# A change to a kernel

A Trainium2 kernel in raw Bass for eight cores. Each change is traced through the code before it is run; then its result is given, and at the end why.

## The inputs

From the reference program:

~~~python
D_MODEL = 1024
BATCH = 1
SEQ = 512
DEPTH = 1
N_MEM = 256
EPS = 1e-6
ATTN_HEADS = 8
ATTN_KV_HEADS = 2
ATTN_HEAD_DIM = 64
WINDOW = 128
ATTN_BLOCK = 128
REL_BUCKETS = 32
REL_MAX_DIST = 128
DN_HEADS = 8
DN_KEY_DIM = 64
DN_VALUE_DIM = 64
DN_CONV = 5
DN_CHUNK = 64
MEM_HEADS = 4
MEM_HEAD_DIM = 128
D_FF = 2816
FFN_CONV = 3
N_BRANCH = 3
ATTN_Q = ATTN_HEADS * ATTN_HEAD_DIM
ATTN_KV = ATTN_KV_HEADS * ATTN_HEAD_DIM
DN_QK = DN_HEADS * DN_KEY_DIM
DN_V = DN_HEADS * DN_VALUE_DIM
MEM_Q = MEM_HEADS * MEM_HEAD_DIM
IN_SPLITS = (ATTN_Q, ATTN_KV, ATTN_KV, DN_QK, DN_QK, DN_V, DN_V, 2 * DN_HEADS, 2 * DN_HEADS, MEM_Q, N_BRANCH * D_MODEL)
D_IN = sum(IN_SPLITS)
kernel_name = "hybrid_gated_swa_deltanet_memory_encoder"
_drawn_inputs = setup_inputs
def setup_inputs(seed: int = 0) -> dict:
    key = jax.random.key(seed)
    ks = jax.random.split(key, 26)
    f32 = jnp.float32
    L = DEPTH
    def nrm(k, shape, scale):
        return jax.random.normal(k, shape, f32) * scale
    def gain(k, shape):
        return 1.0 + 0.05 * jax.random.normal(k, shape, f32)
    dt = jnp.exp(jax.random.uniform(ks[9], (L, 2, DN_HEADS), f32, math.log(1e-3), math.log(1e-1)))
    return {
        "x": nrm(ks[0], (BATCH, SEQ, D_MODEL), 1.0),
        "mem": nrm(ks[1], (BATCH, N_MEM, D_MODEL), 1.0),
        "rel_bias_table": nrm(ks[2], (REL_BUCKETS, ATTN_HEADS), 0.5),
        "norm_mix_g": gain(ks[3], (L, D_MODEL)),
        "w_in": nrm(ks[4], (L, D_MODEL, D_IN), D_MODEL ** -0.5),
        "attn_q_norm_g": gain(ks[5], (L, ATTN_HEAD_DIM)),
        "attn_k_norm_g": gain(ks[6], (L, ATTN_HEAD_DIM)),
        "attn_sink": nrm(ks[7], (L, ATTN_HEADS), 1.0),
        "dn_conv_w": nrm(ks[8], (L, DN_CONV, 2 * DN_QK + DN_V), DN_CONV ** -0.5),
        "dn_a_log": jnp.log(jax.random.uniform(ks[10], (L, 2, DN_HEADS), f32, 1.0, 16.0)),
        "dn_dt_bias": dt + jnp.log(-jnp.expm1(-dt)),
        "dn_out_norm_g": gain(ks[11], (L, DN_VALUE_DIM)),
        "mem_norm_g": gain(ks[12], (L, D_MODEL)),
        "mem_w_kv": nrm(ks[13], (L, D_MODEL, 2 * MEM_Q), D_MODEL ** -0.5),
        "mem_q_norm_g": gain(ks[14], (L, MEM_HEAD_DIM)),
        "mem_k_norm_g": gain(ks[15], (L, MEM_HEAD_DIM)),
        "w_br_attn": nrm(ks[16], (L, ATTN_Q, D_MODEL), ATTN_Q ** -0.5),
        "w_br_dn": nrm(ks[17], (L, DN_V, D_MODEL), DN_V ** -0.5),
        "w_br_mem": nrm(ks[18], (L, MEM_Q, D_MODEL), MEM_Q ** -0.5),
        "w_out": nrm(ks[19], (L, D_MODEL, D_MODEL), D_MODEL ** -0.5),
        "norm_ffn_g": gain(ks[20], (L, D_MODEL)),
        "ffn_w_up": nrm(ks[21], (L, D_MODEL, 2 * D_FF), D_MODEL ** -0.5),
        "ffn_conv_w": nrm(ks[22], (L, FFN_CONV, 2 * D_FF), FFN_CONV ** -0.5),
        "ffn_conv_b": nrm(ks[23], (L, 2 * D_FF), 0.01),
        "ffn_w_down": nrm(ks[24], (L, D_FF, D_MODEL), D_FF ** -0.5),
    }
def setup_inputs(seed=0):
    import zlib
    import numpy as np
    out = dict(_drawn_inputs(seed))
    spreads = {}
    factors = {'attn_q_norm_g': 8.0,
     'attn_k_norm_g': 8.0,
     'attn_sink': 8.0,
     'dn_out_norm_g': 15.179,
     'mem_norm_g': 8.0,
     'mem_q_norm_g': 8.0,
     'mem_k_norm_g': 8.0,
     'ffn_conv_b': 30.087,
     'rel_bias_table': 8.0,
     'norm_ffn_g': 6.062}
    for name, (base, spread) in spreads.items():
        noise = np.random.default_rng([zlib.crc32(name.encode()), seed]).standard_normal(out[name].shape)
        drawn = base * np.exp(spread * noise) if base else spread * noise
        out[name] = __import__('jax').numpy.asarray(drawn.astype(out[name].dtype))
    for name, factor in factors.items():
        out[name] = (out[name] * factor).astype(out[name].dtype)
    return out
~~~

## The kernel

This version passes the check below. Parts that the changes do not touch are left out, as marked.

~~~python
import numpy as np
import concourse.bass as bass
from concourse import mybir
from contextlib import ExitStack
CORES = 8
D, SEQ, P = 1024, 512, 128
KT = D // P
N_MEM = 256
MT = N_MEM // P
D_FF = 2816
EPS = 1e-6
AH, AKV, AD = 8, 2, 64
WINDOW, BUCKETS, MAX_DIST = 128, 32, 128
DH, DK = 8, 64
TAPS, CHUNK = 5, 64
# ... lines 16 to 25 left out
HB = 4
LEVELS = 6
# ... lines 28 to 59 left out
    before = [(OWN * j - 1, 0) for j in range(core)]
# ... lines 61 to 68 left out
    same = half[:, None] == half[None, :]
# ... lines 70 to 76 left out
    upto, after, incl, strict = [], [], [], []
    use = np.zeros((2, P, SLOTS))
# ... lines 79 to 117 left out
    at = 0
# ... lines 119 to 131 left out
    kind = key[0]
# ... lines 133 to 138 left out
    if kind in ("aq", "mq", "z"):
# ... lines 140 to 219 left out
    for k, st in enumerate([("state0",)] + [("chain", k) for k in range(1, OTHERS)]):
# ... lines 221 to 225 left out
    for st in lane:
# ... lines 227 to 247 left out
G_FIRST, D_FIRST, U_FIRST, NTH, UNITS, LAST_USE, UNIT_DONE = {}, {}, {}, {}, [], [], []
G_AT, D_AT, USED_AT = 0, 0, 0
for PLACE, STEP in enumerate(ORDER):
    NTH[STEP] = sum(o[0] == STEP[0] for o in ORDER[:PLACE])
    D_FIRST[STEP] = D_AT
# ... lines 253 to 277 left out
        slot, before, nth = queue.pop(0)
# ... lines 279 to 288 left out
RAW_PLACE = ring_places(RAW_N, *zip(RAW_SINCE, RAW_MORE))
# ... lines 290 to 292 left out
for NUMBER, (_, BEFORE, _) in RAW_PLACE.items():
# ... lines 294 to 302 left out
for NUMBER, (_, BEFORE, _) in HI_PLACE.items():
# ... lines 304 to 314 left out
def encoder_layer(nc, W, out, stop=None):
# ... lines 316 to 321 left out
    with ctx:
# ... lines 323 to 330 left out
        def after(name, shape, dt=F):
            return place(name, shape, at_end[0], dt)
        def signal(name):
            return ctx.enter_context(nc.semaphore(name))
# ... lines 335 to 396 left out
        nm = after("nm", [P, 4, 2, HB, CHUNK])
        yx = after("yx", [P, 4, 2, HB, CHUNK])
        wx = after("wx", [P, 4, HB, CHUNK])
# ... lines 400 to 433 left out
        here = at_end[0]
# ... lines 435 to 461 left out
        def const(name, rows=slice(0, P), cols=None):
            c0, n = CONST_COLS[name]
            lo, hi = (0, n) if cols is None else cols
            return cst[rows, c0 + lo:c0 + hi]
        def slot_mask(name, s):
            w = P if name in ("upto", "after") else CHUNK
            return const(name, cols=(w * s, w * s + w))
        def pair_mask(l):
            return const("pairs", cols=(CHUNK * l, CHUNK * l + CHUNK))
        def param(name, i=0, n=1, rows=slice(0, P)):
            return par[rows, PARAM_COLS[name] + i:PARAM_COLS[name] + i + n]
        g_full, d_full = signal("g_full"), signal("d_full")
        g_free = [signal(f"g_free{i}") for i in range(G_N)]
        d_free = [signal(f"d_free{i}") for i in range(D_N)]
        raw_loaded = [signal(f"raw_loaded{i}") for i in range(RAW_N + sum(RAW_MORE))]
        hi_made, lo_made, unit_used = signal("hi_made"), signal("lo_made"), signal("unit_used")
        act_step, dve_step, pool_step, pe_step = (signal(n) for n in ("act_step", "dve_step", "pool_step", "pe_step"))
        x_in = [signal(f"x_in{t}") for t in range(XT)]
        ident_in, gmix_in, params_in, consts_in, mem_in, gmem_in, ba_in, table_in, bias_out, bias_in, xo_in, gffn_in, stored = (signal(n) for n in (
            "ident_in", "gmix_in", "params_in", "consts_in", "mem_in", "gmem_in", "ba_in", "table_in", "bias_out", "bias_in", "xo_in", "gffn_in", "stored"))
        table_ready, ss_made, var_made, sqrt_made, x_scaled, m_scaled, part_hi, hown_made = (signal(n) for n in (
            "table_ready", "ss_made", "var_made", "sqrt_made", "x_scaled", "m_scaled", "part_hi", "hown_made"))
        hkey_made = signal("hkey_made")
        tap_made, dn_silu, ba_rounded, ba_split, sp_made, softplus_made, beta_made, slots_made = (signal(n) for n in (
            "tap_made", "dn_silu", "ba_rounded", "ba_split", "sp_made", "softplus_made", "beta_made", "slots_made"))
        dn_inverse, dn_scaled, a_scaled, mk_scaled, mq_scaled, bias_masked, keys_scaled, keys_squared = (signal(n) for n in (
            "dn_inverse", "dn_scaled", "a_scaled", "mk_scaled", "mq_scaled", "bias_masked", "keys_scaled", "keys_squared"))
        attn_max, attn_exp, attn_scaled, mem_max, mem_scaled = (signal(n) for n in ("attn_max", "attn_exp", "attn_scaled", "mem_max", "mem_scaled"))
        h2_made = signal("h2_made")
        b_made, em_made, nm_made, kk_made, egl_made, state_made = (signal(n) for n in ("b_made", "em_made", "nm_made", "kk_made", "egl_made", "state_made"))
        vn_made, o_added, o_scaled, m_summed, m_merged, x2_scaled, x2_rooted = (signal(n) for n in (
            "vn_made", "o_added", "o_scaled", "m_summed", "m_merged", "x2_scaled", "x2_rooted"))
        ua_made, conv_made, silu_made, glu_made, y2_in, pads_zero, out_made = (signal(n) for n in (
            "ua_made", "conv_made", "silu_made", "glu_made", "y2_in", "pads_zero", "out_made"))
        SIG = {"g_full": g_full, "unit_used": unit_used}
        ROOTS = {st: i for i, st in enumerate(st for st in ORDER if st[0] in ("xn", "mxn", "dnnorm", "anorm", "mqnorm", "osum", "x2norm") or st == ("mknorm", 1))}
        ROOT_SS = {st: i for i, st in enumerate(st for st in ORDER if st[0] in ("xn", "mxn"))}
        HI_AT, hi_count = {}, 0
        for st in ORDER:
            if st[0] in ("x", "mx"):
                HI_AT[st] = hi_count
                hi_count += 2
            elif st[0] in ("attn_o", "mout", "h2T"):
                HI_AT[st] = hi_count
                hi_count += 1
        def heads(ap):
            return ap.rearrange("p (h d) -> p h d", d=64)
        def unit_no(s, hb):
# ... lines 510 to 515 stand in the diff
            return st == pieces(*st[1])[-1]
        def in_ring(place_, *areas):
            for area in areas:
                if place_ < area.shape[1]:
                    return area[:, place_, :]
                place_ -= area.shape[1]
        def raw_of(u):
# ... lines 523 to 529 left out
        def wait_for_unit(engine, u):
            slot, _, nth = RAW_PLACE[u]
# ... lines 532 to 541 left out
        def runs_of(src, first, step, n):
            v = src[:, first:first + CHUNK]
            return bass.AP(tensor=v.tensor, offset=v.offset, ap=[v.ap[0], [step, n], [1, CHUNK]])
        def compact(dst, first, n):
            return dst[:, P + CHUNK * (first - 1):P + CHUNK * (first - 1 + n)].rearrange("p (j n) -> p j n", j=n)
        def decay_of(kind, s, hb, rows=slice(0, P)):
            return e_in[rows, kind, s, HB * hb:HB * hb + HB]
        block = ctx.enter_context(nc.Block())
        @block.sync
        def _(sync):
            ident = CONST_COLS["upto"][0]
            sync.dma_start(xt[:, 0, :], W["xs"][0]).then_inc(x_in[0], 16)
            sync.dma_start(g_mix[:], W["norm_mix_g"].to_broadcast([P, D])).then_inc(gmix_in, 16)
# ... lines 555 to 558 left out
            def load_unit(u):
                slot, before, _ = RAW_PLACE[u]
# ... lines 561 to 578 left out
            sync.dma_start(g_mem[:], W["mem_norm_g"].to_broadcast([P, D])).then_inc(gmem_in, 16)
            seen = 0
            for st in order:
# ... lines 582 to 590 left out
                if st == ("oT",):
                    sync.wait_ge(o_scaled, 1)
                    sync.dma_start(xo[:], W["xs"][0, HALO:HALO + T, :]).then_inc(xo_in, 16)
                    sync.dma_start(g_ffn[:], W["norm_ffn_g"].to_broadcast([T, D])).then_inc(gffn_in, 16)
# ... lines 595 to 602 left out
                        done += 1
            if stop is None:
                sync.wait_ge(out_made, 1)
                for h in range(2):
                    sync.dma_start(out[:, 512 * h:512 * h + 512], y2[OWN * h:OWN * h + OWN, :]).then_inc(stored, 16)
                sync.wait_ge(stored, 32)
        @block.tensor
        def _(pe):
            mm = nc.tensor.matmul
            steps = [0]
            def tiles_apart(ins):
                steps[0] += 1
                ins.then_inc(pe_step, 1)
                pe.wait_ge(pe_step, steps[0])
            def d_claim(f):
                if f >= D_N:
                    pe.wait_ge(d_free[f % D_N], f // D_N)
                return db[f % D_N]
            def g_claim(f):
                if f >= G_N:
                    pe.wait_ge(g_free[f % G_N], f // G_N)
                return gb[f % G_N]
            def evacuated(f):
                pe.wait_ge(d_free[f % D_N], f // D_N + 1)
            def keep_clock(bank):
                for _ in range(KEEP_CLOCK.get(st[0], 0)):
                    mm(bank[0:T, :], hown_hi[:, 0, 0:T], hown_hi[:, 0:8, 0:64], start=True, stop=True)
            def transposes(f, sources, perm, rows):
                bank = d_claim(f)
                keep_clock(bank)
                for i, src in enumerate(sources):
                    last = nc.tensor.transpose(bank[:, i * rows:(i + 1) * rows], src, perm)
                last.then_inc(d_full, 1)
            ident66 = const("ident", slice(0, T), (0, T))
            exchange = const("exchange", slice(0, T))
            def down_tiles(bank, w, kt, first, final):
                for h in range(2):
                    for q in range(0, OWN, 32):
                        last = mm(bank[OWN * h + q:OWN * h + q + 32, :], act_[:, kt, q:q + 32], w[:, 512 * h:512 * h + 512], start=first, stop=final)
                return last
            def product_piece(key, i, part_):
# ... lines 644 to 647 left out
                if kind == "bap":
                    pe.wait_ge(ba_split, 1)
                    for k in range(KT):
                        for n, (w, x_) in enumerate(((ba_hi, hT_hi), (ba_hi, hT_lo), (ba_lo, hT_hi))):
                            for b in range(2):
                                last = mm(banks[b][0:4 * DH, 0:BANK_W], w[:, k, :], x_[:, k, b * BANK_W:(b + 1) * BANK_W],
# ... lines 654 to 657 left out
                _, k0, nk, _ = units[i]
                if kind == "down":
                    slot, _, nth = RAW_PLACE[u]
# ... lines 661 to 663 left out
                if u in WHOLE:
                    slot, _, nth = RAW_PLACE[u]
# ... lines 666 to 679 left out
                for k in range(nk):
                    kt = k0 + k
                    for n in range(3):
# ... lines 683 to 708 left out
                        for b in range(f_count):
                            last = mm(banks[b][0:rows, :], src, w[:, k, 512 * b:512 * b + 512], start=start, stop=stop)
# ... lines 711 to 714 left out
            def ready_for(key):
                kind = key[0]
                if kind in ("dn", "dq", "bap", "akv"):
                    if key == ("dn", 0):
                        evacuated(D_FIRST[("x", XT - 1)])
                        evacuated(D_FIRST[("x", XT - 1)] + 1)
                    if kind == "akv":
                        pe.wait_ge(hkey_made, 1)
                elif kind == "mkv":
                    evacuated(D_FIRST[("mx", MT - 1)])
                    evacuated(D_FIRST[("mx", MT - 1)] + 1)
                elif kind in ("aq", "mq", "z", "gate"):
                    pe.wait_ge(hown_made, 1)
                elif kind == "by":
                    evacuated((D_FIRST[("attn_o", 1)], D_FIRST[("mout",)], D_FIRST[("oT",)])[key[1]])
            def decs(s, hb):
                f, u, b = D_FIRST[st], of_nth(st), unit_no(s, hb)
                bank = d_claim(f)
                keep_clock(bank)
                pe.wait_ge(b_made, u + 1)
                mm(bank[:, 0:HB * CHUNK], slot_mask("after", s), dec[:, b, 0].rearrange("p h c -> p (h c)"), start=True, stop=True).then_inc(d_full, 1)
            def dec_(s, hb):
                f, t = D_FIRST[st], slot_tile(s)
                banks = [d_claim(f + p) for p in range(2)]
                if of_nth(st) == 0:
                    for i in range(5):
                        evacuated(D_FIRST[("kT",)] + i)
                if s < 2:
                    evacuated(D_FIRST[("qT",)])
                for pair in range(2):
                    for with_q in range(2 if s < 2 else 1):
                        for hf in range(2):
                            chunk = slice(CHUNK * hf, CHUNK * hf + CHUNK)
                            for p in range(2):
                                r, c = slice(64 * p, 64 * p + 64), 2 * hb + pair
# ... lines 750 to 779 stand in the diff
                bank = d_claim(f)
                keep_clock(bank)
                evacuated(f_level(s, hb, LEVELS - 1))
                if of_nth(st) == 0:
                    for i in range(TILES):
                        evacuated(D_FIRST[("nat", 1, i)])
                pe.wait_ge(kk_made, of_nth(st) + 1)
                if s >= 2:
                    for i in range(HB):
                        for part in range(2):
                            for hf in range(2):
                                r = slice(64 * hf, 64 * hf + 64)
                                h = HB * hb + i
                                rhs = kk[r, b, 0, i, :] if part else dn_nat[r, TILES + t, h * 64:h * 64 + 64]
                                last = mm(bank[r, i * 128 + 64 * part:i * 128 + 64 * part + 64], yx[r, b, 0, i, :], rhs, start=True, stop=True)
                    last.then_inc(d_full, 1)
                    return
                for hf in range(2):
                    r = slice(64 * hf, 64 * hf + 64)
                    for i in range(HB):
                        h = HB * hb + i
                        mm(bank[r, i * CHUNK:(i + 1) * CHUNK], yx[r, b, 0, i, :], dn_nat[r, TILES + t, h * 64:h * 64 + 64], start=True, stop=True)
                        j = (1, 3, 0, 2)[i]
                        q = slice(64 * (j % 2), 64 * (j % 2) + 64)
                        o = 256 + (hf * 2 + j // 2) * 64
                        last = mm(bank[q, o:o + 64], kk[r, b, 0, j, :], yx[r, b, 0, j, :], start=True, stop=True)
                    if hf == 0:
                        tiles_apart(last)
                last.then_inc(d_full, 1)
            def mn(s, hb):
                f, b = D_FIRST[st], unit_no(s, hb)
                banks = [d_claim(f + hf) for hf in range(2)]
                evacuated(D_FIRST[("uw", s, hb)])
                u_w = nm[:, b].rearrange("p a h c -> p (a h c)").rearrange("p (h c) -> p h c", h=HB)
                for pair in range(2):
                    for part in range(2):
                        for hf in range(2):
                            r = slice(64 * hf, 64 * hf + 64)
# ... lines 818 to 821 left out
                last.then_inc(d_full, 2)
            def chain(k):
                f = D_FIRST[st]
                for d in range(2):
# ... lines 826 to 835 left out
                    last.then_inc(d_full, 1)
            def scanv(s, hb):
# ... lines 838 to 857 left out
                last.then_inc(d_full, 1)
            def scans(s, hb):
                f, b = D_FIRST[st], unit_no(s, hb)
                bank = d_claim(f)
                pe.wait_ge(vn_made, of_nth(st) + 1)
                if s:
# ... lines 864 to 867 left out
                    last.then_inc(d_full, 1)
# ... lines 869 to 879 left out
                last.then_inc(d_full, 1)
            pe.wait_ge(ident_in, 16)
            for st in order:
# ... lines 883 to 900 left out
                elif kind == "bias_a":
# ... lines 902 to 905 left out
                    mm(bank[0:AH, 0:BIAS_N], btab[0:BUCKETS + 1, :], const("pick", slice(0, BUCKETS + 1)), start=True, stop=True).then_inc(d_full, 1)
                elif kind == "baT":
# ... lines 908 to 914 left out
                    last.then_inc(d_full, 1)
                elif kind == "gates_b":
# ... lines 917 to 929 left out
                    last.then_inc(d_full, 1)
# ... lines 931 to 945 left out
                elif kind == "aT":
                    pe.wait_ge(a_scaled, 1)
                    transposes(f, [aq_n[0:T, t * P:(t + 1) * P] for t in range(4)], exchange, T)
                    for g in range(AKV):
# ... lines 950 to 954 left out
                        last.then_inc(d_full, 1)
                elif kind == "attn_s":
# ... lines 957 to 959 left out
                    for i in range(4):
# ... lines 961 to 963 left out
                        mm(bank[0:T, 0:KEYS], aqT[r, h // 2, :], akT[r, g, :], start=True, stop=True).then_inc(d_full, 1)
                elif kind == "attn_p":
                    pe.wait_ge(attn_scaled, a[0] + 1)
                    for kg, (c0, n) in enumerate(KEY_GROUPS):
# ... lines 968 to 971 left out
                        last.then_inc(d_full, 1)
                elif kind == "attn_o":
# ... lines 974 to 976 left out
                    for kg in range(3):
                        evacuated(D_FIRST[("attn_p", g)] + kg)
                    for p in range(2):
                        for kg, (c0, n) in enumerate(KEY_GROUPS):
                            last = mm(bank[64 * p:64 * p + 64, 0:2 * T].rearrange("p (i q) -> p i q", i=2), akv_n[0:n, kg, ATTN_KV + 64 * g:ATTN_KV + 64 * g + 64],
                                      pT[0:n, kg, p::2, :], start=(kg == 0), stop=(kg == 2))
                    last.then_inc(d_full, 1)
                elif kind == "mkT":
                    pe.wait_ge(mk_scaled, 1)
                    for j in range(2):
                        transposes(f + j, [mkn[:, m, (2 * j + i) * P:(2 * j + i + 1) * P] for i in range(2) for m in range(MT)], const("ident"), P)
# ... lines 988 to 990 left out
                elif kind == "mscore":
                    evacuated(D_FIRST[("mqT",)])
                    for j in range(2):
                        evacuated(D_FIRST[("mkT",)] + j)
                    for j in range(2):
                        bank = d_claim(f + j)
                        for i in range(2):
                            h = 2 * j + i
                            last = mm(bank[0:T, i * N_MEM:(i + 1) * N_MEM], mqT[:, h, :], mkT[:, h, :], start=True, stop=True)
                        last.then_inc(d_full, 1)
# ... lines 1001 to 1004 left out
                elif kind == "mout":
                    bank = d_claim(f)
                    keep_clock(bank)
                    for m in range(MT):
                        evacuated(D_FIRST[("mtrans",)] + m)
                    for h in range(MH):
                        for m in range(MT):
                            last = mm(bank[:, h * T:(h + 1) * T], mv[:, m, h * P:(h + 1) * P], mpT[:, m, h, :], start=(m == 0), stop=(m == MT - 1))
                    last.then_inc(d_full, 1)
                elif kind == "decs":
                    decs(*a)
# ... lines 1016 to 1024 stand in the diff
                    mn(*a)
                elif kind == "chain":
                    chain(*a)
                elif kind == "scanv":
                    scanv(*a)
                elif kind == "scans":
                    scans(*a)
# ... lines 1032 to 1035 left out
                elif kind == "oT":
                    bank = d_claim(f)
                    for c in range(4):
                        pe.wait_ge(o_scaled, c // 2 + 1)
                        last = nc.tensor.transpose(bank[:, c * P:(c + 1) * P], o_nat[:, c * P:(c + 1) * P], const("ident"))
                    last.then_inc(d_full, 1)
# ... lines 1042 to 1054 left out
        def _(act):
            steps = [0]
            copy, activation = nc.scalar.copy, nc.scalar.activation
# ... lines 1058 to 1061 left out
            def splits(place_):
                for u in SPLITS[place_]:
# ... lines 1064 to 1066 left out
                    copy(hi_of(u), raw_of(u)).then_inc(hi_made, 1)
            def filled(f):
                act.wait_ge(d_full, f + 1)
                return db[f % D_N]
# ... lines 1071 to 1076 left out
            def free(ins, f):
                ins.then_inc(d_free[f % D_N], 1)
# ... lines 1079 to 1094 left out
            def product_out(key):
# ... lines 1096 to 1131 left out
                elif kind == "gate":
                    _, b, h = key
# ... lines 1134 to 1146 left out
                elif kind == "up":
                    if key[1] >= 2:
                        act.wait_ge(d_full, D_FIRST[("upT", key[1] - 2)] + 1)
# ... lines 1150 to 1152 left out
            for place_, st in enumerate(order):
# ... lines 1154 to 1167 left out
                elif kind == "x":
                    for j in range(2):
                        src = filled(f + j)[:, :].rearrange("p (k n) -> p k n", k=4)[:, :, 0:X_N[a[0]]]
                        copy(hT_hi[:, 4 * j:4 * j + 4, X_COL[a[0]]:X_COL[a[0]] + X_N[a[0]]], src).then_inc(part_hi, 1)
                elif kind == "mx":
                    for j in range(2):
                        src = filled(f + j)[:, :].rearrange("p (k n) -> p k n", k=4)
                        copy(memT_hi[:, 4 * j:4 * j + 4, P * a[0]:P * a[0] + P], src).then_inc(part_hi, 1)
                elif kind == "bias_a":
                    free(copy(bT[0:AH, :], filled(f)[0:AH, 0:BIAS_N]), f)
                    act.wait_ge(ba_in, 16)
                    copy(ba_hi[:], w_ba[:]).then_inc(ba_rounded, 1)
# ... lines 1180 to 1207 left out
                elif kind == "kT":
                    for c in range(4):
                        free(copy(kT[:, c, 1:TILES, :], filled(f + c)[:, :].rearrange("p (t n) -> p t n", n=P)), f + c)
                    free(copy(kT[:, :, 0, :], filled(f + 4)[:, :].rearrange("p (c n) -> p c n", n=P)), f + 4)
                elif kind == "qT":
                    free(copy(qT[:], filled(f)[:, :].rearrange("p (c n) -> p c n", n=P)), f)
                elif kind == "aT":
                    free(activation(aqT[:], filled(f)[:, 0:4 * T].rearrange("p (c n) -> p c n", n=T), ACT.Identity, scale=param("aq")), f)
                    for g in range(AKV):
                        free(activation(akT[:, g, :], filled(f + 1 + g)[:, 0:KEYS], ACT.Identity, scale=param("ak")), f + 1 + g)
# ... lines 1218 to 1224 left out
                elif kind == "attn_p":
                    for kg, (c0, n) in enumerate(KEY_GROUPS):
                        free(copy(pT[0:n, kg].rearrange("p i q -> p (i q)"), filled(f + kg)[0:n, 0:4 * T]), f + kg)
                elif kind == "attn_o":
                    g = a[0]
                    copy(y_hi[:, 0, 2 * g:2 * g + 2, :], filled(f)[:, 0:2 * T].rearrange("p (i q) -> p i q", i=2)).then_inc(part_hi, 1)
                elif kind == "mkT":
                    for j in range(2):
                        free(activation(mkT[:, 2 * j:2 * j + 2, :], filled(f + j)[:, :].rearrange("p (h m) -> p h m", h=2), ACT.Identity, scale=param("mk")), f + j)
                elif kind == "mqT":
                    free(activation(mqT[:], filled(f)[:, 0:4 * T].rearrange("p (c n) -> p c n", n=T), ACT.Identity, scale=param("mq")), f)
                elif kind == "mscore":
                    act.wait_ge(mem_max, 1)
                    for j in range(2):
# ... lines 1239 to 1242 left out
                        free(ins, f + j)
                elif kind == "mtrans":
                    for m in range(MT):
                        free(copy(mpT[:, m].rearrange("p h q -> p (h q)"), filled(f + m)[:, 0:4 * T]), f + m)
                elif kind == "mout":
                    copy(y_hi[:, 1], filled(f)[:, 0:4 * T].rearrange("p (c q) -> p c q", q=T)).then_inc(part_hi, 1)
                elif kind == "decs":
# ... lines 1250 to 1257 stand in the diff
                    k4 = slice(4 * a[0], 4 * a[0] + 4)
                    free(nc.scalar.mul(m_[:, k4, :], filled(f)[:, 0:4 * T].rearrange("p (c q) -> p c q", q=T), 0.5), f)
                elif kind == "h2T":
                    k4 = slice(4 * a[0], 4 * a[0] + 4)
                    copy(h2_hi[:, k4, :], filled(f)[:, 0:4 * T].rearrange("p (c q) -> p c q", q=T)).then_inc(part_hi, 1)
                elif kind == "upT":
                    c = a[0]
# ... lines 1265 to 1278 left out
        def _(dve):
# ... lines 1280 to 1285 left out
            def splits(place_):
                for u in SPLITS[place_]:
# ... lines 1288 to 1290 left out
                    v.tensor_tensor(lo_of(u), raw_of(u), hi_of(u).bitcast(F), ALU.subtract).then_inc(lo_made, 1)
            def filled(f):
                dve.wait_ge(d_full, f + 1)
                return db[f % D_N]
# ... lines 1295 to 1297 left out
            def evacuated(f):
                dve.wait_ge(d_free[f % D_N], f // D_N + 1)
            def g_evacuated(f):
                dve.wait_ge(g_free[f % G_N], f // G_N + 1)
            def free(ins, f):
                ins.then_inc(d_free[f % D_N], 1)
# ... lines 1304 to 1329 left out
            def product_out(key):
# ... lines 1331 to 1343 left out
                elif kind == "by":
                    _, b, h = key
# ... lines 1346 to 1373 left out
            for place_, st in enumerate(order):
# ... lines 1375 to 1404 left out
                elif kind == "bias_a":
                    dve.wait_ge(ba_rounded, 1)
                    v.tensor_tensor(ba_lo[:], w_ba[:], ba_hi[:].bitcast(F), ALU.subtract).then_inc(ba_split, 1)
# ... lines 1408 to 1412 left out
                elif kind == "gates_a":
                    dve.wait_ge(softplus_made, 1)
                    link(v.scalar_tensor_tensor(sp[:, 0], sp[:, 0], 0.0, sp[:, 1], ALU.max, ALU.add))
                    v.scalar_tensor_tensor(sp[:, 0], sp[:, 0], -1.0, ealog[:].unsqueeze(1).to_broadcast([P, TILES, 16]), ALU.mult, ALU.mult).then_inc(sp_made, 1)
# ... lines 1417 to 1486 left out
                elif kind == "attn_s":
# ... lines 1488 to 1490 left out
                    else:
                        dve.wait_ge(d_full, D_FIRST[("attn_p", 0)] + 3)
# ... lines 1493 to 1510 left out
                elif kind == "attn_o":
                    g = a[0]
                    at = (slice(None), 0, slice(2 * g, 2 * g + 2), slice(None))
                    free(low_part(y_lo[at], filled(f)[:, 0:2 * T].rearrange("p (i q) -> p i q", i=2), y_hi[at], HI_AT[st]), f)
# ... lines 1515 to 1520 left out
                elif kind == "mscale":
                    f = D_FIRST[("mscore",)]
                    evacuated(f + 1)
# ... lines 1524 to 1527 left out
                elif kind == "mout":
                    free(low_part(y_lo[:, 1], filled(f)[:, 0:4 * T].rearrange("p (c q) -> p c q", q=T), y_hi[:, 1], HI_AT[st]), f)
                elif kind == "dec":
                    s, hb = a
                    b = unit_no(s, hb)
                    banks = [filled(f + p) for p in range(2)]
                    dve.wait_ge(em_made, of_nth(st) + 1)
                    for p in range(2):
                        if s < 2:
                            v.tensor_tensor(at_[:, b, p::2], heads(banks[p][:, 256:384]), dec[:, b, 0, p::2], ALU.mult)
                        free(v.tensor_tensor(nn[:, b, p::2], heads(banks[p][:, 0:128]), dec[:, b, 1, p::2], ALU.mult), f + p)
# ... lines 1539 to 1556 stand in the diff
                    bank = filled(f)
                    flat = nm[:, b].rearrange("p a h c -> p (a h c)")
                    beta = b_slot[:, s, HB * hb:HB * hb + HB]
                    if s >= 2:
                        free(v.tensor_tensor(flat.rearrange("p (h c) -> p h c", h=HB), bank[:, :].rearrange("p (h c) -> p h c", h=HB), wide(beta, 128), ALU.mult), f)
                    else:
                        v.tensor_tensor(nm[:, b, 0], heads(bank[:, 0:256]), wide(beta), ALU.mult)
                        free(v.tensor_copy(flat[:, 256:512], bank[:, 256:512]), f)
                elif kind == "mn":
                    s, hb = a
                    b = unit_no(s, hb)
                    banks = [filled(f + h)[:, 0:256].rearrange("p (i m c) -> p i m c", i=2, m=2) for h in range(2)]
                    dve.wait_ge(egl_made, of_nth(st) + 1)
                    for h in range(2):
                        dst = MN[:, 2 * (s - 2) + h, 2 * hb:2 * hb + 2]
                        v.tensor_tensor(dst[:, :, 0, :], nn[:, b, 2 * h:2 * h + 2, :], banks[h][:, :, 0, :], ALU.subtract)
                        free(v.tensor_copy(dst[:, :, 1, :], banks[h][:, :, 1, :]), f + h)
                elif kind == "state0":
                    for s in range(2, SLOTS):
                        for hb in range(2):
                            for h in range(2):
                                evacuated(D_FIRST[("mn", s, hb)] + h)
                    for d in range(2):
                        j = 0 if d == 0 else OTHERS - 1
                        ins = v.tensor_scalar(S[:, d], MN[:, j, :, 1, :], const("chain", cols=(OTHERS * d + j, OTHERS * d + j + 1)), None, ALU.mult)
                    ins.then_inc(state_made, 1)
                elif kind == "chain":
                    for d in range(2):
                        j = a[0] if d == 0 else OTHERS - 1 - a[0]
                        mask = const("chain", cols=(OTHERS * d + j, OTHERS * d + j + 1))
                        bank = filled(f + d)[:, 0:256].rearrange("p (i c) -> p i c", i=4)
                        free(v.scalar_tensor_tensor(S[:, d], MN[:, j, :, 1, :], mask, bank, ALU.mult, ALU.add), f + d)
                elif kind == "scanv":
                    s, hb = a
                    b = unit_no(s, hb)
                    bank = filled(f)
                    beta = b_slot[:, s, HB * hb:HB * hb + HB]
                    evacuated(D_FIRST[("uw", s, hb)])
                    link(v.tensor_tensor(vn[:, hb], heads(bank[:, 0:256]), wide(beta), ALU.mult))
                    v.tensor_tensor(vn[:, hb], nm[:, b, 0], vn[:, hb], ALU.subtract).then_inc(vn_made, 1)
# ... lines 1597 to 1599 left out
                elif kind == "scans":
# ... lines 1601 to 1612 left out
                    for d in range(2):
                        hf = s if d == 0 else 1 - s
# ... lines 1615 to 1620 left out
                elif kind == "osum":
                    inverse_root(st_o[:], DK)
                    for hb in range(2):
                        x3 = heads(o_nat[:, 256 * hb:256 * hb + 256])
                        v.tensor_tensor(x3, x3, wide(st_o[:, HB * hb:HB * hb + HB]), ALU.mult).then_inc(o_scaled, 1)
# ... lines 1626 to 1635 left out
                elif kind == "x2norm":
# ... lines 1637 to 1639 left out
                    v.tensor_tensor(st_x[0:T, 8:9], st_x[0:T, 8:9], const("valid", slice(0, T)), ALU.mult).then_inc(x2_rooted, 1)
# ... lines 1641 to 1661 left out
        def _(pool):
# ... lines 1663 to 1687 left out
            for place_, st in enumerate(order):
# ... lines 1689 to 1730 left out
                elif kind == "decs":
# ... lines 1732 to 1734 left out
                    if n == 0:
# ... lines 1736 to 1738 left out
                        pool.wait_ge(d_full, fk + 1)
                    elif n >= 4:
                        pool.wait_ge(d_full, D_FIRST[("mn",) + divmod(n - 4 + 4, 2)] + 2)
# ... lines 1742 to 1749 left out
                elif kind == "levw":
# ... lines 1751 to 1758 left out
                    if l >= 2:
                        pool.wait_ge(d_full, D_FIRST[("levw", s, hb, l - 2)] + 1)
                    say(g_.tensor_tensor(nm[:, b, l % 2], nn[:, b], four(pair_mask(l)), ALU.mult), nm_made)
                    if l == LEVELS - 1:
# ... lines 1763 to 1766 left out
                        if s >= 2:
                            eye = const("ident64").unsqueeze(1).to_broadcast([P, HB, CHUNK])
                            egl = e_gl[:, s, :, 2 * hb:2 * hb + 2]
                            for h in range(2):
                                ins = g_.tensor_tensor(nn[:, b, 2 * h:2 * h + 2, :], const("ident64").unsqueeze(1).to_broadcast([P, 2, CHUNK]), wide(egl[:, h, :]), ALU.mult)
# ... lines 1772 to 1828 left out
~~~

## The check

Each version is built for the chip and then run in the instruction-level simulator with its race detector on. The run must end, and the outputs must be finite and agree with the reference within bounds. A version can fail by a data race, a semaphore race, a deadlock, NaN or inf, wrong values, a read of memory that it has not written, or a refusal by the build. The simulator fills memory that was never written with NaN and refuses most reads of bytes that still belong to an earlier tile. The race detector takes semaphore waits and drains, with what follows from them, as order. Queue order serves between TensorE's matmuls and transposes, except in the row-tile case below; on another engine it does not order a compute instruction's write after an earlier compute instruction's read, whatever the distance. It also counts as data races, when nothing orders them, two engines on one PSUM bank and 32-partition quadrant, reads included; two matmuls from different row tiles of one tiling mode into one bank and quadrant; and two Pool instructions in which different Q7 cores both read or both write the same 16 partitions, the cores being counted from each operand's start partition. A wait on an engine's compute instruction covers its earlier compute instructions. Most reads of SBUF or PSUM bytes last written under another tensor's name are refused, padding included.

## Change 1, to the kernel above

~~~diff
--- before.py
+++ after.py
@@ -510,6 +510,7 @@
             return 2 * (s % 2) + hb
         def of_nth(st):
             return NTH[st]
+        ROW_HALVES = [(slice(0, 64), slice(64, 128)), (slice(64, 128), slice(0, 64))]
         def f_level(s, hb, l):
             return D_FIRST[("levy" if l else "levw", s, hb, l)]
         def last_piece(st):
@@ -750,30 +751,54 @@
                                 keys, o = kT[r, c, t, chunk], 256 * with_q + 64 * pair
                                 last = mm(banks[p][64 * hf:64 * hf + 64, o:o + 64], keys, qT[r, c, chunk] if with_q else keys, start=True, stop=True)
                 last.then_inc(d_full, 2)
-            def levw(s, hb, l):
-                f, b = D_FIRST[st], unit_no(s, hb)
-                bank = d_claim(f)
-                keep_clock(bank)
-                pe.wait_ge(nm_made, of_nth(st) + 1)
+            def levw(s, l):
+                f, (b0, b1) = D_FIRST[("levw", s, 0, l)], [unit_no(s, hb) for hb in range(2)]
+                here, there = d_claim(f), d_claim(f + 1)
+                pe.wait_ge(nm_made, NTH["levw", s, 1, l] + 1)
                 if l > 0:
-                    evacuated(f_level(s, hb, l - 1))
+                    for hb in range(2):
+                        evacuated(f_level(s, hb, l - 1))
+                    for i in range(HB):
+                        for r, _ in ROW_HALVES:
+                            mm(here[r, i * CHUNK:(i + 1) * CHUNK], nm[r, b0, l % 2, i, :], yx[r, b0, 1, i, :], start=True, stop=True)
+                        for r, o in ROW_HALVES:
+                            last = mm(there[o, i * CHUNK:(i + 1) * CHUNK], nm[r, b1, l % 2, i, :], yx[r, b1, 1, i, :], start=True, stop=True)
+                    last.then_inc(d_full, 2)
+                    return
                 for i in range(HB):
-                    for hf in range(2):
-                        r = slice(64 * hf, 64 * hf + 64)
-                        rhs = const("ident64", r) if l == 0 else yx[r, b, 1, i, :]
-                        last = mm(bank[r, i * CHUNK:(i + 1) * CHUNK], nm[r, b, l % 2, i, :], rhs, start=True, stop=True)
+                    for r, _ in ROW_HALVES:
+                        mm(there[r, 256 + i * CHUNK:256 + (i + 1) * CHUNK], nm[r, b1, 0, i, :], const("ident64", r), start=True, stop=True)
+                for i in range(HB + 1):
+                    if i < HB:
+                        for r, _ in ROW_HALVES:
+                            mm(here[r, i * CHUNK:(i + 1) * CHUNK], nm[r, b0, 0, i, :], const("ident64", r), start=True, stop=True)
+                    if i > 0:
+                        for r, o in ROW_HALVES:
+                            last = mm(there[o, (i - 1) * CHUNK:i * CHUNK], const("ident64", r), nm[r, b1, 0, i - 1, :], start=True, stop=True)
+                last.then_inc(d_full, 2)
+            def levy(s, l):
+                f, (b0, b1) = D_FIRST[("levy", s, 0, l)], [unit_no(s, hb) for hb in range(2)]
+                here, there = d_claim(f), d_claim(f + 1)
+                for hb in range(2):
+                    evacuated(D_FIRST[("levw", s, hb, l)])
+                for i in range(HB):
+                    for r, _ in ROW_HALVES:
+                        mm(here[r, i * CHUNK:(i + 1) * CHUNK], wx[r, b0, i, :], yx[r, b0, 0, i, :], start=True, stop=True)
+                    for r, o in ROW_HALVES:
+                        if l < LEVELS - 1:
+                            mm(there[o, 256 + i * CHUNK:256 + (i + 1) * CHUNK], yx[r, b1, 0, i, :], wx[r, b1, i, :], start=True, stop=True)
+                        else:
+                            last = mm(there[o, i * CHUNK:(i + 1) * CHUNK], wx[r, b1, i, :], yx[r, b1, 0, i, :], start=True, stop=True)
+                if l == LEVELS - 1:
+                    last.then_inc(d_full, 2)
+                    return
+                for i in range(HB):
+                    for r, _ in ROW_HALVES:
+                        last = mm(here[r, 256 + i * CHUNK:256 + (i + 1) * CHUNK], yx[r, b0, 0, i, :], wx[r, b0, i, :], start=True, stop=True)
                 last.then_inc(d_full, 1)
-            def levy(s, hb, l):
-                f, b = D_FIRST[st], unit_no(s, hb)
-                bank = d_claim(f)
-                keep_clock(bank)
-                evacuated(D_FIRST[("levw", s, hb, l)])
                 for i in range(HB):
-                    for hf in range(2):
-                        r = slice(64 * hf, 64 * hf + 64)
-                        last = mm(bank[r, i * CHUNK:(i + 1) * CHUNK], wx[r, b, i, :], yx[r, b, 0, i, :], start=True, stop=True)
-                        if l < LEVELS - 1:
-                            last = mm(bank[r, 256 + i * CHUNK:256 + (i + 1) * CHUNK], yx[r, b, 0, i, :], wx[r, b, i, :], start=True, stop=True)
+                    for r, _ in ROW_HALVES:
+                        last = mm(there[r, i * CHUNK:(i + 1) * CHUNK], wx[r, b1, i, :], yx[r, b1, 0, i, :], start=True, stop=True)
                 last.then_inc(d_full, 1)
             def uw(s, hb):
                 f, b, t = D_FIRST[st], unit_no(s, hb), slot_tile(s)
@@ -1016,9 +1041,11 @@
                 elif kind == "dec":
                     dec_(*a)
                 elif kind == "levw":
-                    levw(*a)
+                    if a[1] == 1:
+                        levw(a[0], a[2])
                 elif kind == "levy":
-                    levy(*a)
+                    if a[1] == 1:
+                        levy(a[0], a[2])
                 elif kind == "uw":
                     uw(*a)
                 elif kind == "mn":
@@ -1250,8 +1277,11 @@
                     b = unit_no(*a)
                     free(activation(dec[:, b, 0].rearrange("p h c -> p (h c)"), filled(f)[:, 0:HB * CHUNK], ACT.Exp), f)
                 elif kind == "levw":
-                    if a[2]:
+                    if 0 < a[2] < LEVELS - 1:
                         free(copy(wx[:, unit_no(a[0], a[1])].rearrange("p h c -> p (h c)"), filled(f)[:, 0:HB * CHUNK]), f)
+                elif kind == "levy":
+                    if a[2] == LEVELS - 1:
+                        free(copy(yx[:, unit_no(a[0], a[1]), 0].rearrange("p h c -> p (h c)"), filled(f)[:, 0:HB * CHUNK]), f)
                 elif kind == "zT":
                     free(copy(zT[:], filled(f)[:, 0:4 * T].rearrange("p (c q) -> p c q", q=T)), f)
                 elif kind == "mgT":
@@ -1539,18 +1569,23 @@
                 elif kind == "levw":
                     s, hb, l = a
                     b = unit_no(s, hb)
-                    if l == 0:
-                        eye = const("ident64").unsqueeze(1).to_broadcast([P, HB, CHUNK])
+                    eye = const("ident64").unsqueeze(1).to_broadcast([P, HB, CHUNK])
+                    if l == 0 and hb == 0:
                         dve.wait_ge(nm_made, of_nth(st) + 1)
                         v.tensor_tensor(yx[:, b, 0], eye, nm[:, b, 0], ALU.subtract)
                         free(v.tensor_tensor(yx[:, b, 1], eye, heads(filled(f)[:, 0:HB * CHUNK]), ALU.subtract), f)
+                    elif l == 0:
+                        eye = const("ident64").unsqueeze(1).to_broadcast([P, 2 * HB, CHUNK])
+                        free(v.tensor_tensor(yx[:, b].rearrange("p a h c -> p (a h) c"), eye, heads(filled(f)[:, :]), ALU.subtract), f)
+                    elif l == LEVELS - 1:
+                        free(v.tensor_tensor(wx[:, b], eye, heads(filled(f)[:, 0:HB * CHUNK]), ALU.subtract), f)
                 elif kind == "levy":
                     s, hb, l = a
                     b = unit_no(s, hb)
-                    n = 2 if l < LEVELS - 1 else 1
-                    y = yx[:, b].rearrange("p a h c -> p (a h c)")[:, 0:n * HB * CHUNK]
-                    evacuated(f_level(s, hb, l - 1))
-                    free(v.tensor_tensor(y, y, filled(f)[:, 0:n * HB * CHUNK], ALU.subtract), f)
+                    if l < LEVELS - 1:
+                        y = yx[:, b].rearrange("p a h c -> p (a h c)")
+                        evacuated(f_level(s, hb, l - 1))
+                        free(v.tensor_tensor(y, y, filled(f)[:, :], ALU.subtract), f)
                 elif kind == "uw":
                     s, hb = a
                     b = unit_no(s, hb)
~~~

### Trace

1. Hunks in order.
 - `ROW_HALVES` is added: (0:64, 64:128), (64:128, 0:64).
 - TensorE `levw(s, l)` and `levy(s, l)` now treat both head blocks together, with `here` = d bank f and `there` = f + 1; they touch `nm`, `yx`, `wx`, `nm_made`, `d_full`. Their `keep_clock` calls go.
 - The TensorE dispatch calls them only when `a[1] == 1`.
 - ScalarE copies `wx` only for 0 < l < 5, and at `levy` l = 5 copies the bank to `yx[..., 0]`.
 - VectorE takes one wide subtract for l = 0, hb = 1; writes `wx` at `levw` l = 5; and skips `levy` at l = 5.

2. Does the algebra hold for hb = 0? For l = 1..4, `nm.T @ yx1` gives W, and Y loses `wx.T @ yx0` while X loses `yx0.T @ wx`, as before. At l = 5, VectorE stores `eye - W` in `wx`, so `wx.T @ yx0` = (I − YN)Y = Y − YNY, which ScalarE copies whole. The value equals the old one.

3. Does the row swap for hb = 1 return home? At l = 0, `there[o, ...]` takes `ident64.T @ nm[r]`, so N lands in the opposite half, and `there[r, 256...]` takes `nm[r].T` in place. The l = 0 subtract then leaves Y swapped and X native.
 For l > 0, `there[o]` = `nm[r].T @ yx[r, b1, 1]`, so W is swapped, beside Y. In `levy`, `there[o, 256...]` = `yx0[r].T @ wx[r]` returns to native rows, where X lives; `there[r, 0...]` = `wx[r].T @ yx0[r]` stays swapped with Y. At l = 5 the product goes to `there[o]`, native again, which is what `uw` reads. The layout closes.

4. Shapes: for l = 0, hb = 1, `yx[:, b]` becomes [128, 8, 64], `heads(filled(f)[:, :])` is [128, 8, 64], and `eye` broadcasts to 2·HB = 8. Column order matches: 0:256 for Y, 256:512 for X. Each matmul writes 64 columns. The VectorE instruction has one PSUM input, which the Trainium skill's PSUM page allows.

5. Counts: `levw` puts `d_full` +2 on its last matmul, `levy` at l < 5 gives +1 after the last `here` matmul and +1 after the last `there` matmul, and l = 5 gives +2. Two banks, two counts. Consecutive f for hb 0 and 1 rests on `ORDER`, whose building is left out. `nm_made` is awaited at the hb = 1 count, which covers hb = 0 if Pool makes it first; the start of the Pool branch is left out.

6. Is each bank freed exactly once? `levw` l = 0 by VectorE for both blocks; l = 1..4 by ScalarE; l = 5 by VectorE. `levy` l = 1..4 by VectorE; l = 5 by ScalarE. No double and no missing free, so the later `evacuated` waits can be met.

7. Does VectorE's new `wx` write at l = 5 race with ScalarE's `wx` at l = 4 or TensorE's reads of it? VectorE waits in `filled(f)` for `levw` l = 5, which TensorE issues after `levy` l = 4, whose matmuls waited for ScalarE's free. That chain covers both. ScalarE's new `yx` write at l = 5 sits behind `d_full` of `levy` l = 5, whose matmuls are the last readers of `yx0` before it; `uw` waits `evacuated(f_level(s, hb, LEVELS - 1))`. Ordered.

8. Now PSUM banks by row tile. In `levw` with l > 0, `here[r]` comes from row tile r. `there[o]` comes from row tile 0 into partitions 64–127 and from row tile 64 into 0–63. Each quadrant of each bank sees one row tile only, so that branch is clean. `levy` at l = 5 has the same pattern and is clean too.

9. At l = 0, does `there` see two? First loop, i = 0..3: `mm(there[r, 256 + ...], nm[r, b1, 0, i, :], ...)`: row tile 0 into partitions 0–63 and row tile 64 into 64–127. Second loop: i = 0 issues two `here` matmuls; i = 1 issues two more, then `mm(there[o, 0:64], const("ident64", r), ...)`: row tile 0 into partitions 64–127, and row tile 64 into 0–63. So quadrants 0 and 1 of bank `there` are written from row tile 0 (columns 256..511) and then from row tile 64 (columns 0..255). The columns are disjoint, but the conflict is per bank and quadrant.

10. Does anything order them? Between the last `there[r]` and the first `there[o]` stand four `here` matmuls and no wait: no `tiles_apart`, no `pe.wait_ge`, no drain. The check says queue order serves on TensorE except across row tiles. The Trainium skill's PSUM page says software must synchronise different row tiles on one bank. The TensorE page reports ordered starts and ends, but also overlapping execution of separate tiles; it does not make spacing a fence. The four `here` matmuls go to another bank and carry no semaphore. In the kept `uw` branch for s < 2, the same kind of crossing is parted by `tiles_apart(last)`, which waits on `pe_step`.

11. `levy` for l = 1..4 repeats it. `there[o, 256...]` comes from row tile r into o; after eight `here` X products comes `there[r, 0...]`, from row tile r into r. Partitions 0–63 get row tile 64 first, then row tile 0. The intervening `last.then_inc(d_full, 1)` is an increment that TensorE does not wait on, so it orders nothing here.

12. Could an earlier wait cover it? `evacuated` and `d_claim` stand at the head of each function, before both groups. No wait lies between the groups in either function.

13. Weighing: algebra, layout, frees and cross-engine order close. The fault left is two row tiles writing one bank and quadrant without a wait, met first at the first `levw` with l = 0 and repeated in every slot. The spacing with `here` matmuls looks meant to keep the groups apart in time, and the detector could accept that distance, which leaves some doubt. By the stated rule the forecast is a data race on PSUM.

Verdict before the run: it fails with a data race (chance of passing: 30 in 100).

### Result

The version failed with a data race.

~~~text
PsumBankConflict: PSUM bank conflict (core 0): PE WRITE(d_bank1) and the earlier PE WRITE(d_bank1) both use PSUM bank 5, partitions 64-95, and nothing orders them: the earlier instruction is PE instruction #790 and engine PE is only synchronized with PE instructions through #766. PSUM collision: two Tensor Engine matmuls from different row tiles (stationary operands at SBUF partitions 64 and 0, tiling mode 64x64) write the same PSUM bank quadrant (partitions 64-127 and 64-127) without ordering. The PE array runs different row tiles of one tiling mode concurrently; on trn2 this is NRT error 1004 (PSUM_COLLISION) at 4 or more fp32 columns per matmul and silently wrong sums at 1-2 columns.
Prior Instruction I-1391 :  PE Matmult out=[dt.float32@d_bank1_set+33216:[[512, 64], [1, 64]]] in=[dt.float32@cst_49_set+242717:[[3747, 64], [1, 64]], dt.float32@nm_100_set+131776:[[2048, 64], [1, 64]]] start_tensor_calc=True stop_tensor_calc=True tile_size=(64, 64) tile_position=(64, 64) 
Current Instruction I-1396 :  PE Matmult out=[dt.float32@d_bank1_set+32768:[[512, 64], [1, 64]]] in=[dt.float32@nm_100_set+512:[[2048, 64], [1, 64]], dt.float32@cst_49_set+2909:[[3747, 64], [1, 64]]] start_tensor_calc=True stop_tensor_calc=True tile_size=(64, 64) tile_position=(0, 64) 
~~~

## Trying a fix

Step 9 found this: I-1391 is the i = 3 `there[r, 256 + ...]` product of row tile 64, I-1396 the first `there[o, ...]` of row tile 0, in bank 5. Step 11's `levy` crossing is the same slip. Each needs a wait between its groups, which `tiles_apart` supplies.

~~~diff
--- before.py
+++ after.py
@@ -768,5 +768,6 @@
                 for i in range(HB):
                     for r, _ in ROW_HALVES:
-                        mm(there[r, 256 + i * CHUNK:256 + (i + 1) * CHUNK], nm[r, b1, 0, i, :], const("ident64", r), start=True, stop=True)
+                        last = mm(there[r, 256 + i * CHUNK:256 + (i + 1) * CHUNK], nm[r, b1, 0, i, :], const("ident64", r), start=True, stop=True)
+                tiles_apart(last)
                 for i in range(HB + 1):
                     if i < HB:
@@ -787,5 +788,5 @@
                     for r, o in ROW_HALVES:
                         if l < LEVELS - 1:
-                            mm(there[o, 256 + i * CHUNK:256 + (i + 1) * CHUNK], yx[r, b1, 0, i, :], wx[r, b1, i, :], start=True, stop=True)
+                            last = mm(there[o, 256 + i * CHUNK:256 + (i + 1) * CHUNK], yx[r, b1, 0, i, :], wx[r, b1, i, :], start=True, stop=True)
                         else:
                             last = mm(there[o, i * CHUNK:(i + 1) * CHUNK], wx[r, b1, i, :], yx[r, b1, 0, i, :], start=True, stop=True)
@@ -793,4 +794,5 @@
                     last.then_inc(d_full, 2)
                     return
+                tiles_apart(last)
                 for i in range(HB):
                     for r, _ in ROW_HALVES:
~~~

Each `tiles_apart` marks the last `there` product of the first group and waits for it, which covers the earlier ones, before the row tiles cross. The marked products carry no `d_full` increment, so those counts stay, and `steps[0]` keeps `pe_step` in line. The open risk is a second fault in left-out code, such as the order of head blocks in `ORDER` or Pool's reuse of `nm`; the algebra and frees close, so a pass is likely. Chance of passing: 86 in 100.

The patched version passed the check.

The pass confirms that a `pe_step` wait between the groups in `levw` at l = 0 and in `levy` at l = 1..4 satisfies the check; the patched version was not run on a chip. No run tested the `levy` hunk alone. The patch cures the fault, and `here` and `there` products stay interleaved. It gives up the overlap of the first group's tail with the `here` products that follow each wait, although they use another bank.

## Why change 1 failed

The rule comes from the check and from the Trainium skill's PSUM page: two TensorE writes from different row tiles of one tiling mode into one bank and quadrant need synchronisation, which issue order does not supply. Before the change, `levw` and `levy` wrote `bank[r, ...]` from row tile r only, so no quadrant of a bank met a second row tile within a step.

The hazard is real on trn2 (error 1004 at 4 or more columns). Whether the four intervening matmuls would hide it on a chip was not tested.

The trace in hindsight. Steps 9 and 10 decided it, and they hold. Step 9 worked the example on partitions 0–63; the detector met the upper half first, which the same step also lists, because `ROW_HALVES` begins with r = 0:64 and o = 64:128. Step 11's second crossing is real by the same rule; the first run stopped before it could report it, and the patched version parts it as well. Step 5 rested on left-out `ORDER` and Pool lines; the passing run bears out its counts in the simulator, and the algebra of steps 2 and 3 within the check's bounds.

To carry over. When a change alters which row tiles write a PSUM bank, for instance by sending products to swapped partition halves, list for each bank and quadrant the row tile of every writer, and between two different row tiles of one tiling mode look for a semaphore wait or a drain that orders them; matmuls to another bank in between do not count as one.
